# A change to a kernel

A Trainium2 kernel in raw Bass. Each change is traced through the code before it is run; then its result is given, and at the end why.

## The inputs

From the reference program:

~~~python
D_MODEL = 1024
BATCH = 1
SEQ = 256
DEPTH = 2
GRID_W = 64
CTX_LEN = 256
ROPE_THETA = 10000.0
NORM_EPS = 1e-6
SUBLN_EPS = 1e-5
LN_EPS = 1e-5
Q_BLOCK = 128
A_GROUPS = 8
A_WIDTH = D_MODEL // 2
A_GROUP_DIM = A_WIDTH // A_GROUPS
A_CHUNK = 128
B_HEADS = 4
B_HEAD_DIM = 64
B_V_DIM = 2 * B_HEAD_DIM
B_WIDTH = B_HEADS * B_V_DIM
B_QK = B_HEADS * 2 * B_HEAD_DIM
EVEN_IN = 3 * A_WIDTH + 2 * B_QK + 2 * B_WIDTH
EVEN_MIX = A_WIDTH + B_WIDTH
EVEN_SPLITS = (A_WIDTH, 2 * A_WIDTH, 3 * A_WIDTH, 3 * A_WIDTH + B_QK,
               3 * A_WIDTH + 2 * B_QK, 3 * A_WIDTH + 2 * B_QK + B_WIDTH)
C_HEADS = 8
C_NOPE = 128
C_ROPE = 64
C_V = 128
C_Q_RANK = 256
C_KV_RANK = 128
C_WIDTH = C_HEADS * C_V
ODD_IN = C_Q_RANK + C_KV_RANK + C_ROPE + C_WIDTH
ODD_SPLITS = (C_Q_RANK, C_Q_RANK + C_KV_RANK, C_Q_RANK + C_KV_RANK + C_ROPE)
N_EVEN = (DEPTH + 1) // 2
N_ODD = DEPTH // 2
F32 = jnp.float32
GLA_HEADS = 4
GLA_VW = D_MODEL // 2
GLA_DV = GLA_VW // GLA_HEADS
GLA_LORA = 16
def setup_inputs(seed=0):
    out = dict(first_inputs(seed))
    for name, value in second_inputs(seed + 1).items():
        if name != "x":
            out[name + "_2"] = value
    return out
def setup_inputs(seed=0):
    import zlib
    import numpy as np
    out = dict(_drawn_inputs(seed))
    spreads = {}
    factors = {'norm_w': 4.775,
     'ada_b': 3.534,
     'a_bs': 7.172,
     'a_ln_w': 7.886,
     'a_ln_b': 8.0,
     'b_lq1': 4.838,
     'b_lk1': 2.781,
     'b_lq2': 200.0,
     'b_lk2': 4.395,
     'b_subln_w': 6.906,
     'c_q_norm_w': 8.0,
     'c_kv_norm_w': 8.0,
     'gla_a_b_2': 4.827,
     'gla_norm_g_2': 4.761,
     'rwkv_w2_2': 8.0,
     'rwkv_a0_2': 3.099,
     'rwkv_k_k_2': 3.323,
     'rwkv_lnx_g_2': 2.803,
     'rwkv_lnx_b_2': 4.949}
    for name, (base, spread) in spreads.items():
        noise = np.random.default_rng([zlib.crc32(name.encode()), seed]).standard_normal(out[name].shape)
        drawn = base * np.exp(spread * noise) if base else spread * noise
        out[name] = __import__('jax').numpy.asarray(drawn.astype(out[name].dtype))
    for name, factor in factors.items():
        out[name] = (out[name] * factor).astype(out[name].dtype)
    return out
~~~

## The kernel

This version passes the check below. Parts that the changes do not touch are left out, as marked.

~~~python
import math
from contextlib import ExitStack, contextmanager
import numpy as np
import concourse.bass as bass
from concourse import mybir
F32 = mybir.dt.float32
F32R = mybir.dt.float32r
BF16 = mybir.dt.bfloat16
U32 = mybir.dt.uint32
ALU = mybir.AluOpType
ACT = mybir.ActivationFunctionType
AX_X = mybir.AxisListType.X
P = 128
D = 1024
KC = D // P
T = 256
TC = 512
SLOT = 2048
SLOTS = 4
WB = SLOT // KC
PARTS = 4
PART = SLOT // PARTS
BANK = 512
BANKS = 8
A_W, A_G = 512, 8
B_H, B_D, B_V = 4, 64, 128
C_H, C_N, C_R, C_V, C_Q, C_KV = 8, 128, 64, 128, 256, 128
G_H, G_K, G_V, G_LORA, G_TAU = 4, 64, 128, 16, 16.0
# ... lines 29 to 49 left out
def constants():
    i = np.arange(P)
    tiles = lambda a: np.concatenate([a[:P], a[P:]], -1)
    parts = {
        "ident": np.eye(P),
        "ones": np.ones((P, P)),
        "headones": (i[:, None] // 64 == i[None, :] // 64) * 1.0,
# ... lines 57 to 62 stand in the diff
    parts["axcos"], parts["axsin"] = tiles(ca), tiles(sa)
    c, s = rope_tables(S_D)
    parts["cosA"], parts["sinA"] = tiles(c), tiles(s)
    c, s = rope_tables(I_D)
    parts["cosI"], parts["sinI"] = tiles(c), tiles(s)
# ... lines 68 to 71 left out
    at, off = {}, 0
    for name, a in parts.items():
        at[name] = (off, a.shape[1])
        off += a.shape[1]
    return np.concatenate(list(parts.values()), 1).astype(np.float32), at
def masks():
# ... lines 78 to 80 left out
    parts = {"before": chunk & (a < b), "upto": chunk & (a <= b)}
# ... lines 82 to 87 left out
    at, off = {}, 0
    for name, x in parts.items():
        at[name] = (off, x.shape[1])
        off += x.shape[1]
    return np.concatenate(list(parts.values()), 1).astype(np.uint32), at
CONST, CONST_AT = constants()
# ... lines 94 to 104 left out
ROW_AT, _o = {}, 0
for _n, _w in ROWS:
    ROW_AT[_n] = (_o, _w)
    _o += _w
NROWS = _o
class Steps:
    def __init__(self, sem):
        self.sem, self.n = sem, 0
    def step(self, ins):
        ins.then_inc(self.sem, 1)
        self.n += 1
        return self.n
    def settle(self, eng, n=None):
        eng.wait_ge(self.sem, self.n if n is None else n)
def spread(ap, axis, n):
    a = ap.unsqueeze(axis)
    shape = list(a.shape)
    shape[axis] = n
    return a.broadcast_to(shape)
class Core:
    def __init__(self, nc, ctx, dram):
# ... lines 126 to 128 left out
        self.ident = self.sb("ident", [P, P])
        self.cols = self.sb("cols", [P, COLS2])
        self.ring = [self.sb(f"ring{s}", [P, SLOT]) for s in range(SLOTS)]
        self.bank = [ctx.enter_context(nc.psum_tensor(f"bank{b}", [P, BANK], F32)) for b in range(BANKS)]
        self.landed = [self.sem(f"weights_landed{s}") for s in range(SLOTS)]
        self.filled = self.sem("bank_filled")
        self.drained = {"act": self.sem("act_drained"), "dve": self.sem("dve_drained")}
        self.nfilled = 0
        self.hi = [self.sb(f"w_hi{i}", [P, PART], F32R) for i in range(PARTS)]
        self.lo = [self.sb(f"w_lo{i}", [P, PART], F32R) for i in range(PARTS)]
        self.hi_ready, self.lo_ready, self.consumed = self.sem("w_hi_ready"), self.sem("w_lo_ready"), self.sem("w_consumed")
        self.nparts = 0
        self.split_ahead = 0
        self.ndrained = {"act": 0, "dve": 0}
# ... lines 143 to 148 left out
        self.free_at = []
        self.fed = 0
        self.taken = 0
    def sb(self, name, shape, dt=F32):
        self.made[name] = self.made.get(name, 0) + 1
        if self.made[name] > 1:
            name = f"{name}_{self.made[name]}"
        return self.ctx.enter_context(self.nc.sbuf_tensor(name, shape, dt))
# ... lines 157 to 162 left out
    def sem(self, name):
        return self.whole.enter_context(self.nc.semaphore(name))
    def col(self, name, i=0, n=1):
        o = COL_AT[name][0] + i
        return self.cols[:, o:o + n] if o < COLS2 else self.cols1[:, o - COLS2:o - COLS2 + n]
    def feed(self, sync, count):
        end = min(len(self.plan), self.taken_before + count + SLOTS)
        while self.fed < end:
            b = self.fed
            if b >= SLOTS:
                sync.wait_ge(*self.free_at[b - SLOTS])
            src, n = self.plan[b]
# ... lines 175 to 177 left out
            sync.dma_start(dst, src).then_inc(self.landed[b % SLOTS], 16)
            self.fed += 1
    def ask_root(self, dve, x, scale, eps, src=None):
        dve.tensor_scalar(x, x if src is None else src, scale, eps, ALU.mult, ALU.add).then_inc(self.radicand, 1)
# ... lines 182 to 191 left out
    def take(self, pe):
        b = self.taken
        pe.wait_ge(self.landed[b % SLOTS], 16 * (b // SLOTS + 1))
# ... lines 195 to 198 left out
class Fills:
    def __init__(self, k, owners):
        self.k, self.owners = k, owners
        self.base = k.nfilled
        self.dbase = dict(k.ndrained)
        seen = dict(self.dbase)
        self.count = []
        for o in owners:
            seen[o] += 1
            self.count.append((o, seen[o]))
        k.ndrained.update(seen)
    def bank(self, n):
        return self.k.bank[n % BANKS]
    def wait_free(self, pe, n):
        if n >= BANKS:
            owner, count = self.count[n - BANKS]
            pe.wait_ge(self.k.drained[owner], count)
    def wait_drained(self, eng, n):
        owner, count = self.count[n]
        eng.wait_ge(self.k.drained[owner], count)
    def fill(self, ins):
        ins.then_inc(self.k.filled, 1)
        self.k.nfilled += 1
    def wait_full(self, eng, n):
        eng.wait_ge(self.k.filled, self.base + n + 1)
# ... lines 224 to 246 stand in the diff
        act.wait_ge(k.landed[b % SLOTS], 16 * (b // SLOTS + 1))
        if g >= PARTS:
            act.wait_ge(k.consumed, g - PARTS + 1)
        act.activation(k.hi[g % PARTS][:, 0:n], src, ACT.Copy).then_inc(k.hi_ready, 1)
    def low(self, eng, h):
# ... lines 252 to 254 left out
        src, n = self.source(h)
        eng.wait_ge(k.hi_ready, g + 1)
        eng.tensor_tensor(k.lo[g % PARTS][:, 0:n], src, k.hi[g % PARTS][:, 0:n].bitcast(F32), ALU.subtract).then_inc(k.lo_ready, 1)
    def parts(self, pe, h):
        k, g, w = self.k, self.h0 + h, self.widths[h // PARTS]
        pe.wait_ge(k.hi_ready, g + 1)
        pe.wait_ge(k.lo_ready, g + 1)
# ... lines 262 to 265 left out
    def wait_done(self, eng, h):
        eng.wait_ge(self.k.consumed, self.h0 + h + 1)
class Ahead:
    def __init__(self, k):
        self.split = Split(k, [k.plan[k.taken][1] // KC], ahead=True)
        k.split_ahead = PARTS
    def high(self, act):
        for h in range(PARTS):
            self.split.high(act, h)
# ... lines 275 to 293 stand in the diff
        def _(pe):
            if norm:
                norm.tensor(pe)
            for b in range(n):
# ... lines 298 to 303 stand in the diff
                    w = split.parts(pe, PARTS * b + part)
                    if norm and b == 0:
                        norm.wait_chunk(pe, KC // PARTS * (part + 1) - 1)
                    for i, (kind, arg) in enumerate(outs(b)):
# ... lines 308 to 322 left out
        def program(name, eng):
            act, low = name == "act", name == low_on
            if norm and act:
                norm.squares(eng)
            for b in range(-1, n):
                for h in range(PARTS * (b + 1), PARTS * (b + 2)):
                    if h < PARTS * n and act:
                        split.high(eng, h)
                    if h < PARTS * n and low:
                        split.low(eng, h)
                if norm and b == -1 and name != "pool":
                    (norm.scalar if act else norm.vector)(eng)
                if b >= 0 and name != "pool":
                    for i in range(len(outs(b))):
# ... lines 337 to 342 stand in the diff
        def _(act):
            program("act", act)
        @block.vector
# ... lines 346 to 348 left out
        def _(pool):
            program("pool", pool)
        @block.sync
# ... lines 352 to 358 stand in the diff
    if kind == "act":
        return eng.activation(dst, src, func)
    return eng.tensor_copy(dst, src)
def plan_columns(k, w, c0, c1):
    for c in range(c0, c1, WB):
        n = min(WB, c1 - c)
        k.plan.append((w.rearrange("(k p) n -> p k n", p=P)[:, :, c:c + n], KC * n))
def setup(k):
    nc, d = k.nc, k.d
    k.h = k.sb("residual", [P, KC, TC])
    k.ones = k.sb("ones", [P, P])
    k.cols1 = k.sb("cols1", [P, NCOLS - COLS2])
    loaded = k.sem("setup_loaded")
    with nc.Block() as block:
# ... lines 373 to 379 left out
        def _(act):
            o = CONST_AT["ident"][0]
            act.dma_start(k.ident[:, :], d["const"][:, o:o + P]).then_inc(loaded, 16)
            o = CONST_AT["ones"][0]
            act.dma_start(k.ones[:, :], d["const"][:, o:o + P]).then_inc(loaded, 16)
# ... lines 385 to 398 stand in the diff
            @block.scalar
            def _(act):
                k.act.step(act.activation(cond[:, :, :].rearrange("p k c -> p (k c)"), k.col("cond", 0, 16), ACT.Silu))
                k.act.settle(act)
                act.activation(parts[:, :, 0:2], cond[:, :, :], ACT.Copy).then_inc(ready, 1)
                for h in range(PARTS * n):
# ... lines 405 to 411 stand in the diff
                pe.wait_ge(ready, 2)
                for b in range(n):
                    if 2 <= b < KC + 2:
                        rms.sum(pe, b - 2)
                    if b >= MOD_BANKS:
                        pe.wait_ge(k.drained["dve"], k.ndrained["dve"] + b - MOD_BANKS + 1)
                    for part in range(PARTS):
                        hi, lo = split.parts(pe, PARTS * b + part)
                        for c in range(KC // PARTS):
                            cc = KC // PARTS * part + c
                            pe.matmul(k.bank[b % MOD_BANKS][0:4, 0:WB], parts[:, cc, :], hi[:, c, :], start=(cc == 0), stop=False,
                                      skip_group_check=True)
# ... lines 424 to 438 stand in the diff
                    if b < n:
                        for part in range(PARTS):
# ... lines 441 to 465 stand in the diff
        self.squared, self.summed, self.scaled, self.rounded, self.ready = (
            k.sem(f"{s}_{layer}") for s in ("squared", "summed", "scaled", "rounded", "normed"))
        self.rstd = rstd[:, 0:tokens]
    def square(self, act, c):
        act.activation(self.work[:, c, 0:self.tokens], self.k.h[:, c, 0:self.tokens], ACT.Square).then_inc(self.squared, 1)
    def sum(self, pe, c):
        pe.wait_ge(self.squared, c + 1)
        mm = pe.matmul(self.k.bank[7][:, 0:self.tokens], self.k.ones[:, :], self.work[:, c, 0:self.tokens], start=(c == 0), stop=(c == KC - 1))
        if c == KC - 1:
            mm.then_inc(self.summed, 1)
    def stats(self, dve):
        k = self.k
        dve.wait_ge(self.summed, 1)
        k.ask_root(dve, self.rstd, 1.0 / D, 1e-6, k.bank[7][:, 0:self.tokens])
# ... lines 480 to 486 stand in the diff
            k.root(act, self.rstd)
        done = []
        for c in range(KC + 1):
            if c < KC:
# ... lines 491 to 494 left out
                else:
                    for s in range(self.tokens // T):
                        o = self.work[:, c, s * T:s * T + T]
                        k.act.step(act.activation(o, o, ACT.Identity, bias=k.mod[:, self.layer, c, s:s + 1],
                                                  scale=k.mod[:, self.layer, 8 + c, s:s + 1]))
                done.append(k.act.n)
            if c >= 1:
                k.act.settle(act, done[c - 1])
                act.activation(self.out[0][:, c - 1, 0:self.tokens], self.work[:, c - 1, 0:self.tokens], ACT.Copy).then_inc(self.rounded, 1)
    def vector(self, dve):
        k, n = self.k, self.tokens
# ... lines 506 to 511 stand in the diff
            if c >= 2:
                dve.wait_ge(self.rounded, c - 1)
                dve.tensor_tensor(lo[:, c - 2, 0:n], self.work[:, c - 2, 0:n], hi[:, c - 2, 0:n].bitcast(F32), ALU.subtract).then_inc(self.ready, 1)
    def wait_chunk(self, pe, c):
        pe.wait_ge(self.ready, c + 1)
def alone(k, norm):
    with k.nc.Block() as block:
        k.begin()
        ahead = Ahead(k)
# ... lines 521 to 537 left out
class EarlySquares:
    def __init__(self, k, rms, name):
        self.k, self.rms = k, rms
        n = rms.tokens
        self.sq, self.acc = k.sb(f"sq_{name}", [P, 2, n]), k.sb(f"sq_acc_{name}", [P, n])
        self.squared, self.added = k.sem(f"chunks_squared_{name}"), k.sem(f"squares_added_{name}")
    def begin(self, counts, loaded, n_loaded):
        self.steps = self.k.dve.n
        self.drained = [c["dve"] for c in counts]
    def tensor(self, pe, b):
        if b < KC // 2:
            return
        k, bank = self.k, self.k.bank[7][:, 0:self.rms.tokens]
        pe.wait_ge(self.added, KC - 3)
        pe.matmul(bank, k.ones[:, :], self.acc[:, :], start=True, stop=False)
        for j in range(2):
            pe.wait_ge(self.squared, KC - 1 + j)
            mm = pe.matmul(bank, k.ones[:, :], self.sq[:, j, :], start=False, stop=j == 1)
        mm.then_inc(self.rms.summed, 1)
    def scalar(self, act, b):
        k, n = self.k, self.rms.tokens
        act.wait_ge(k.dve.sem, self.steps + n // T * (b + 1))
        act.wait_ge(k.drained["dve"], self.drained[b])
        if b:
            act.wait_ge(self.added, 2 * b - 1)
        for j in range(2):
            act.activation(self.sq[:, j, :], k.h[:, 2 * b + j, 0:n], ACT.Square).then_inc(self.squared, 1)
    def vector(self, dve, b):
        if b == KC // 2 - 1:
            return
        dve.wait_ge(self.squared, 2 * b + 2)
        if b == 0:
            dve.tensor_tensor(self.acc[:, :], self.sq[:, 0, :], self.sq[:, 1, :], ALU.add).then_inc(self.added, 1)
        else:
            for j in range(2):
                dve.wait_ge(self.added, 2 * b - 1 + j)
                dve.tensor_tensor(self.acc[:, :], self.acc[:, :], self.sq[:, j, :], ALU.add).then_inc(self.added, 1)
    def gpsimd(self, pool, b):
        pass
class Totals:
    def __init__(self, k, name):
        self.k = k
        self.acc = k.small_f32[:, KC * T:(KC + 2) * T].rearrange("p (c t) -> p c t", c=2)
        self.summed, self.added = k.sem(f"ln_totals_{name}"), k.sem(f"pairs_added_{name}")
    def begin(self, counts, loaded, n_loaded):
        self.counts = counts
    def tensor(self, pe, b):
        if b < KC // 2:
            return
        k = self.k
        pe.wait_ge(self.added, 2)
        for j in range(2):
            pe.matmul(k.bank[6][:, 0:T], k.ones[:, :], self.acc[:, j, :], start=j == 0, stop=False)
        pe.wait_ge(k.drained["dve"], self.counts[b - 1]["dve"])
        for j in range(2):
            mm = pe.matmul(k.bank[6][:, 0:T], k.ones[:, :], k.y[:, KC - 2 + j, :], start=False, stop=j == 1)
        mm.then_inc(self.summed, 1)
    def scalar(self, act, b):
        pass
    def vector(self, dve, b):
        k, y = self.k, self.k.y
        if b < KC // 2 - 1:
            at = slice(2 * b + 2, 2 * b + 4)
            k.dve.step(dve.tensor_tensor(y[:, at, :], k.xh[:, at, :].bitcast(F32), k.xl[:, at, :].bitcast(F32), ALU.add))
        if b in (1, 2):
            dve.wait_ge(k.drained["dve"], self.counts[b]["dve"])
            if b == 2:
                dve.wait_ge(self.added, 1)
            dve.tensor_tensor(self.acc, y[:, 0:2, :] if b == 1 else self.acc, y[:, 2 * b:2 * b + 2, :], ALU.add).then_inc(self.added, 1)
    def gpsimd(self, pool, b):
        pass
def project_out(k, src, tokens, update, name, beside):
    per = 2 if tokens == T else 1
    outs = [("feature", [(0, P), (P, 2 * P)])] if per == 2 else [("feature", [(0, P)]), ("feature", [(P, 2 * P)])]
    project(k, src, tokens, [WB] * (D // WB), lambda b: outs,
            lambda kind, eng, b, i, bank: update(eng, 2 * b + i, bank), lambda b, i: "dve", beside=beside)
def to_feature_major(k, jobs, name, project_next=False):
# ... lines 615 to 617 left out
    with nc.Block() as block:
        k.begin()
        ahead = Ahead(k) if project_next else None
        fills = Fills(k, ["dve" if pairs else ("act", "dve")[n % 2] for n in range(len(jobs))])
        def views(n):
            dst = jobs[n][1][0] if pairs else jobs[n][1]
            src = fills.bank(n)[0:dst.shape[0], 0:len(jobs[n][0]) * P]
# ... lines 625 to 634 left out
        def _(act):
            if ahead:
                ahead.high(act)
            for n in range(0, len(jobs), 1 if pairs else 2):
                fills.wait_full(act, n)
                if pairs:
                    act.activation(jobs[n][1][0], views(n), ACT.Copy).then_inc(highs, 1)
                else:
                    fills.drain(n, act.activation(jobs[n][1], views(n), ACT.Copy))
        @block.vector
        def _(dve):
            for n in range(0 if pairs else 1, len(jobs), 1 if pairs else 2):
                fills.wait_full(dve, n)
                if pairs:
                    dve.wait_ge(highs, n + 1)
                    fills.drain(n, dve.tensor_tensor(jobs[n][1][1], views(n), jobs[n][1][0].bitcast(F32), ALU.subtract))
# ... lines 651 to 659 left out
def rope_axial(eng, k, x, cos, sin, heads, tmp, S=None):
    S = S or k.pool
# ... lines 662 to 666 left out
    for s in range(2):
        for e in range(2):
            S.step(eng.tensor_tensor(t4[:, :, s, e, :], x4[:, :, s, 1 - e, :], spread(s4[:, s, e, :], 1, heads), ALU.mult))
    S.settle(eng)
    x3, t3 = x.rearrange("p (h d) -> p h d", h=heads), tmp.rearrange("p (h d) -> p h d", h=heads)
# ... lines 672 to 684 stand in the diff
        self.rms = rms
        self.k, self.proj, self.wsT, self.row, self.const, self.mix, self.lam = k, proj, wsT, row, const, mix, lam
        self.tmp = mix[:, 0, A_W:2 * A_W]
        self.vn = mix[:, 1:3, A_W:2 * A_W]
        self.lprod = mix[:, 3, A_W:A_W + 2 * B_D]
        self.stats = k.sb("stats", [P, 4, 6])
        self.mean = k.sb("mean", [P, 4, 2])
        self.rstd = k.sb("rstd", [P, 4])
        self.lsum = k.sb("lsum", [P, 2])
        self.normed, self.mixed, self.gated, self.lams = (k.sem(n) for n in ("v_normed", "v_mixed", "gated", "lambda_sums"))
    def begin(self, counts, loaded, n_loaded):
        self.counts, self.loaded, self.n_loaded = counts, loaded, n_loaded
# ... lines 697 to 710 left out
    def scalar(self, act, b):
        if b == 4:
            act.wait_ge(self.lams, 1)
            act.activation(self.lsum[:, :], self.lsum[:, :], ACT.Exp).then_inc(self.lams, 1)
            self.k.root(act, self.rstd[:, :])
    def gpsimd(self, pool, b):
        if b < 10:
            return
        k = self.k
        m, c0 = (b - 10) // 2, (3 * A_W, 4 * A_W)[b % 2]
        pool.wait_ge(self.loaded, self.n_loaded)
        pool.wait_ge(k.drained["dve"], self.counts[9]["dve"])
        cos, sin = self.const("axcos")[:, m * B_D:m * B_D + B_D], self.const("axsin")[:, m * B_D:m * B_D + B_D]
        rope_axial(pool, k, self.proj[:, m, c0:c0 + 512], cos, sin, 2 * B_H, self.tmp)
        k.pool.settle(pool)
    def norm(self, dve, m):
        S, x = self.k.dve, self.vn[:, m % 2, :]
# ... lines 728 to 733 left out
        dve.tensor_tensor(x, x, self.row("a_ln_b"), ALU.add).then_inc(self.normed, 1)
    def gate(self, dve, m):
        S, out = self.k.dve, self.mix[:, m, 0:A_W]
# ... lines 737 to 748 left out
    def vector(self, dve, b):
        k, S = self.k, self.k.dve
        if b == 4:
            dve.wait_ge(self.loaded, self.n_loaded)
            dve.wait_ge(self.rms.ready, KC)
# ... lines 754 to 756 left out
            dve.wait_ge(k.drained["act"], self.counts[3]["act"])
# ... lines 758 to 781 left out
def diff_attention(k, proj, qT, kT, row, nlam, mix):
# ... lines 783 to 794 left out
    combined, turned, turned_out = k.sem("combined"), k.sem("turned"), k.sem("turned_out")
    mixed, squared, finished = k.sem("attended"), k.sem("out_squared"), k.sem("finished")
    keys = lambda m: (0, TC) if m < 2 else (T, TC)
    with nc.Block() as block:
# ... lines 799 to 839 left out
        def _(act):
            for u in range(n_units + 4):
                if u < n_units:
# ... lines 843 to 846 left out
                    for j in range(2):
                        act.activation(prob[:, u % 3, j, 0:b - a], k.bank[4 * (u % 2) + j][:, 0:b - a], ACT.Exp,
                                       bias=mx[:, u % 3, j:j + 1], scale=B_D ** -0.5,
# ... lines 850 to 913 left out
def attention(k, units, n_keys, scores_of, value_of, scale, bias_of, store, name):
# ... lines 915 to 922 left out
    normed, turned, turned_out = k.sem(f"normed_{name}"), k.sem(f"turned_{name}"), k.sem(f"turned_out_{name}")
    mixed, stored = k.sem(f"attended_{name}"), k.sem(f"stored_{name}")
    bank = lambda u: k.bank[(0, 1, 6, 7)[u % 4]][:, 0:n_keys]
    with nc.Block() as block:
        k.begin()
        ahead = Ahead(k)
# ... lines 929 to 971 left out
        def _(dve):
            S = k.dve
            for u in range(N + 4):
                if u < N:
# ... lines 976 to 979 left out
                    if bias_of is not None:
# ... lines 981 to 985 left out
                        src = prob[:, u % 3, :]
# ... lines 987 to 1006 left out
def odd_project(k, xn, cq, ckv, zT, norm):
    def outs(b):
# ... lines 1009 to 1011 left out
    def store(name, eng, b, i, bank):
# ... lines 1013 to 1055 left out
def odd_queries(k, cqT, ckvT, qnT, qr, knT, v):
    nc = k.nc
    with nc.Block() as block:
# ... lines 1059 to 1105 left out
        def _(act):
            for n in range(0, len(jobs), 2):
                dst, src = piece(n)
                fills.wait_full(act, n)
                fills.drain(n, act.activation(dst, src, ACT.Copy))
        @block.vector
        def _(dve):
            for n in range(1, len(jobs), 2):
                dst, src = piece(n)
                fills.wait_full(dve, n)
                fills.drain(n, dve.tensor_copy(dst, src))
# ... lines 1117 to 1136 left out
def load(k, name, pairs):
    nc = k.nc
    loaded = k.sem(f"loaded_{name}")
    with nc.Block() as block:
# ... lines 1141 to 1145 left out
        def _(act):
            for dst, src in pairs:
                act.dma_start(dst, src).then_inc(loaded, 16)
            act.wait_ge(loaded, 16 * len(pairs))
def first_block(k):
    nc, d = k.nc, k.d
    h = k.h
    def residual(layer):
        def update(dve, n, bank):
            for s in range(2):
                c, o, which = (n, h[:, n, s * T:s * T + T], s) if layer == 0 else (n + s, h[:, n + s, 0:T], 0)
                ins = dve.scalar_tensor_tensor(out=o, in0=bank[:, s * T:s * T + T], scalar=k.mod[:, layer, 16 + c, which:which + 1],
                                               in1=o, op0=ALU.mult, op1=ALU.add)
                if s == 0:
                    k.dve.step(ins)
# ... lines 1161 to 1176 stand in the diff
            modulation(k, rms)
            with k.room():
                proj = k.sb("proj", [P, 4, 7 * A_W])
# ... lines 1180 to 1186 stand in the diff
                for c0, dst in ((3 * A_W, qT), (4 * A_W, kT)):
                    for m in range(4):
                        jobs.append(([proj[:, m, c0 + P * f:c0 + P * f + P] for f in range(4)], dst[:, :, m * P:m * P + P]))
                to_feature_major(k, jobs, "even_qk")
# ... lines 1191 to 1196 left out
            rms = RmsNorm(k, 1, TC, rstd, "sums")
            project_out(k, mixT, TC, residual(0), "even", EarlySquares(k, rms, "even"))
        with k.room():
# ... lines 1200 to 1202 left out
            with k.room():
                xn = k.sb("xn1_hi", [P, KC, TC], F32R), k.sb("xn1_lo", [P, KC, TC], F32R)
# ... lines 1205 to 1230 left out
            def store(dve, unit, bank):
# ... lines 1232 to 1243 left out
            rms = RmsNorm(k, None, T, rstd, "sums", (k.xh, k.xl))
# ... lines 1245 to 1249 left out
class LayerNorm:
    def __init__(self, k, g, b, name, work, totalled):
        self.k, self.g, self.b, self.totalled = k, g, b, totalled
        self.y = k.y
        self.work, self.mean, self.rstd = work[:, 0:KC, :], work[:, KC, :], work[:, KC + 1, :]
        if not k.norms:
            k.ln_sems = [k.sem(s) for s in ("ln_summed", "ln_centred", "ln_squared", "ln_scaled", "ln_rounded", "ln_ready")]
        self.summed, self.centred, self.squared, self.scaled, self.rounded, self.ready = k.ln_sems
        self.before, self.chunks = k.norms, KC * k.norms
        k.norms += 1
    def tensor(self, pe):
        k = self.k
        for c in range(KC):
            pe.wait_ge(self.squared, self.chunks + c + 1)
            mm = pe.matmul(k.bank[7][:, 0:T], k.ones[:, :], self.work[:, c, :], start=(c == 0), stop=(c == KC - 1))
        mm.then_inc(self.summed, 1)
# ... lines 1266 to 1289 left out
        k, S = self.k, self.k.dve
# ... lines 1291 to 1315 left out
def recurrent_project(k, b, loads, beside):
    whole = [("feature", [(0, P), (P, 2 * P)])]
    kinds = {"lora": [("feature", [(64, 160), (0, 64)])], "gal": [("feature", [(0, G_LORA)])], "raw": whole, "gq": whole, "gk": whole,
             "gv": [("token", 0), ("token", 1)], "gg": [("token", 0), ("token", 1)]}
    def store(kind, eng, blk, i, bank):
        name = RECURRENT[blk][0]
        both = bank[:, :].rearrange("p (a t) -> p a t", a=2)
# ... lines 1323 to 1332 left out
    project(k, (k.xh, k.xl), T, [n for _, n in RECURRENT], lambda blk: kinds[RECURRENT[blk][0]], store,
            lambda blk, i: "dve" if blk < 2 else "act", loads=loads, beside=beside)
class Preparation:
    def __init__(self, k, b, const):
        self.k, self.b, self.const = k, b, const
        self.shifted, self.lora, self.low, self.gates, self.logs, self.scans, self.cums, self.exps, self.norm_sq, self.norm_sum = (
            k.sem(n) for n in ("lora_shifted", "lora_ready", "low_rank_done", "gates_ready", "gla_logs", "gla_scans", "decay_sums",
                               "exps", "kk_squared", "kk_summed"))
    def begin(self, counts, loaded, n_loaded):
        self.counts, self.loaded, self.n_loaded = counts, loaded, n_loaded
# ... lines 1343 to 1405 left out
    def gpsimd(self, pool, blk):
        pass
    def shift(self, dve, c0, c1):
        k, S, x, d = self.k, self.k.dve, self.b["raw"], self.b["shift"]
# ... lines 1410 to 1417 left out
        k, b, S, const = self.k, self.b, self.k.dve, self.const
# ... lines 1419 to 1497 left out
            S.step(dve.scalar_tensor_tensor(out=A(b["at"]), in0=A(kk), scalar=-1.0, in1=A(b["la"]), op0=ALU.mult, op1=ALU.mult))
# ... lines 1499 to 1511 left out
    kinds = [("XT", "bt", "at", "joinT1", 8), ("LT", "bt", "at", "before", 8), ("X", "at", "bt", "join1", 8),
             ("MakT", "kt", "at", "before", 8), ("MrbT", "bt", "rt", "upto", 8), ("MrkT", "kt", "rt", "upto", 8),
             ("AT", "gki", "gqi", "upto", 4)]
# ... lines 1515 to 1559 left out
    for _ in levels:
# ... lines 1561 to 1613 left out
    outs, outs_out = k.sem("chunk_outputs"), k.sem("chunk_outputs_drained")
    rows = lambda h: slice(64 * (h % 2), 64 * (h % 2) + 64)
# ... lines 1616 to 1701 left out
                S.step(dve.tensor_tensor(b["S"][:, :, :], b["S"][:, :, :], spread(b["gdec"][:, :, last], 2, P), ALU.mult))
                S.settle(dve)
                dve.wait_ge(s3, 2 * c + 1)
                dve.tensor_tensor(b["S"][:, :, :], b["S"][:, :, :], k.bank[5][:, 0:2 * P].rearrange("p (f e) -> p f e", f=2),
                                  ALU.add).then_inc(s3_out, 1)
# ... lines 1707 to 1777 left out
        y, xh, xl = k.y[:, n:n + 2, :], k.xh[:, n:n + 2, :].bitcast(F32), k.xl[:, n:n + 2, :].bitcast(F32)
# ... lines 1779 to 1799 left out
        const = lambda name: cpart[:, P + 2:P + 2 + T]
# ... lines 1801 to 1804 left out
        mix = k.sb("mix2", [P, 2, D])
# ... lines 1806 to 1891 left out
    def __init__(self, k, b, const, norm, work):
        self.k, self.b, self.const, self.norm = k, b, const, norm
        flat = work.rearrange("p c t -> p (c t)")
        self.relu = flat[:, 0:6 * T].rearrange("p (n m t) -> p n m t", n=3, m=2)
        self.tmp, self.tmp_pool = flat[:, 6 * T:8 * T], flat[:, 8 * T:10 * T]
        self.best = k.sb("best8", [P, 2, 8])
        self.rotated, self.turned, self.turned_out, self.scored, self.rectified, self.used, self.q_pool, self.q_dve, self.q_turned = (
            k.sem(n) for n in ("index_rotated", "index_turned", "index_turned_out", "index_scored", "rectified", "relu_used",
                               "q_rotated_pool", "q_rotated_dve", "q_turned"))
    def begin(self, counts, loaded, n_loaded):
        self.counts, self.loaded, self.n_loaded = counts, loaded, n_loaded
    def bank(self, n):
        return self.k.bank[(2, 6, 7, 3)[n % 4]]
# ... lines 1905 to 1949 left out
        src = bank[:, 0:cols]
# ... lines 1951 to 1977 left out
    def gpsimd(self, pool, blk):
        if blk != 6:
            return
        b, const = self.b, self.const
        pool.wait_ge(self.loaded, self.n_loaded)
        pool.wait_ge(self.norm.ready, self.norm.chunks + KC)
        pool.wait_ge(self.k.drained["act"], self.counts[4]["act"])
        rotate_halves(pool, self.k.pool, b["q"][:, :, 0:WB], 2, const("cosA"), const("sinA"), self.tmp_pool, self.q_pool)
# ... lines 1986 to 1998 left out
        S, const, best = self.k.dve, self.const, self.best
        score, bias = self.b["score"], self.b["bias"]
# ... lines 2001 to 2005 left out
        for _ in range(TOPK // 8):
# ... lines 2007 to 2019 left out
        k, b, const, S = self.k, self.b, self.const, self.k.dve
# ... lines 2021 to 2090 left out
STEPS = ROUND * PAIR
POOL_ROUNDS = 5
HALF_J = P_N // 2
GROUP = 4
# ... lines 2095 to 2104 left out
class Peer:
    def __init__(self, k, layer, hidden, qT, keys, iota):
        self.k, self.layer, self.hidden, self.qT, self.keys = k, layer, hidden, qT, keys
# ... lines 2108 to 2125 left out
        at = 0
# ... lines 2127 to 2151 left out
        self.b0, self.h0 = k.taken, k.nparts
# ... lines 2153 to 2158 left out
        slot = (self.b0 + s) % SLOTS
# ... lines 2160 to 2165 left out
        slot = (self.b0 + s) % SLOTS
# ... lines 2167 to 2316 left out
        k, S = self.k, self.k.dve
# ... lines 2318 to 2366 left out
        S, gate = self.k.dve, self.gate
# ... lines 2368 to 2374 left out
        k, S = self.k, self.k.dve
# ... lines 2376 to 2389 left out
        at = bass.ds(r * (STEPS * GROUP) + n * GROUP, GROUP)
# ... lines 2391 to 2428 left out
    def vector(self, dve):
# ... lines 2430 to 2468 left out
        for q in range(KC // 2):
            at = slice(2 * q, 2 * q + 2)
# ... lines 2471 to 2473 left out
        for q in range(KC // 2):
            at = slice(2 * q, 2 * q + 2)
            dve.scalar_tensor_tensor(out=y[:, at, :], in0=y[:, at, :], scalar=DN_ALPHA,
                                     in1=k.bank[q][:, :].rearrange("p (c t) -> p c t", c=2), op0=ALU.mult, op1=ALU.add).then_inc(self.updated, 1)
    def gpsimd(self, pool):
        with pool.Fori(0, POOL_ROUNDS) as r:
            for s in range(ROUND):
                for q in range(PARTS):
                    self.low(pool, r, s, q)
        pool.wait_ge(self.applied, 2 * HALF_J)
        pool.memset(self.k.ones, 1.0).then_inc(self.ones_ready, 1)
    def load_slot(self, sync, side, r, s, j):
        k = self.k
        slot = (self.b0 + s) % SLOTS
# ... lines 2488 to 2506 left out
        norm = LayerNorm(k, ("mix_g", 8 * layer), ("mix_b", 8 * layer), f"mix{layer}", view(HALF_J, KC + 2), totalled)
# ... lines 2508 to 2533 left out
    for c0, c1 in recurrent_columns():
# ... lines 2535 to 2538 left out
    for c0, c1 in ((kw, end), (qi, kw), (kv, qi), (q, kv)):
# ... lines 2540 to 2542 left out
def second_block(k, out):
# ... lines 2544 to 2547 left out
    k.ones = k.small_f32[:, SMALL // 2 - P:SMALL // 2]
# ... lines 2549 to 2552 left out
    norm = LayerNorm(k, ("ffn_g", 8), ("ffn_b", 8), "ffn1", k.sb("ln_work", [P, KC + 2, T]), totalled)
    stored = k.sem("out_stored")
    with nc.Block() as block:
# ... lines 2556 to 2567 left out
        def _(sync):
            for c in range(0, KC, 2):
                sync.wait_ge(norm.rounded, norm.chunks + c + 2)
                sync.dma_start(out.rearrange("(k p) t -> p k t", p=P)[:, c:c + 2, :], norm.work[:, c:c + 2, :]).then_inc(stored, 16)
# ... lines 2572 to 2580 stand in the diff
    plan_columns(k, d["odd_w_in"], C_Q + C_KV + C_R, C_Q + C_KV + C_R + D)
    for g in range(2):
        k.plan.append((d["c_wq_b"].rearrange("(k p) n -> p k n", p=P)[:, :, 768 * g:768 * g + 768], 2 * 768))
    k.plan.append((d["c_wkv_b"], SLOT))
# ... lines 2585 to 2591 left out
        k.xh, k.xl = k.sb("x_hi", [P, KC, T], F32R), k.sb("x_lo", [P, KC, T], F32R)
# ... lines 2593 to 2637 left out
~~~

## The check

Each version is built for the chip and then run in the instruction-level simulator with its race detector on. The run must end, and the outputs must be finite and agree with the reference within bounds. A version can fail by a data race, a semaphore race, a deadlock, NaN or inf, wrong values, a read of memory that it has not written, or a refusal by the build. The simulator fills memory that was never written with NaN and refuses most reads of bytes that still belong to an earlier tile.

## Change 1, to the kernel above

~~~diff
--- before.py
+++ after.py
@@ -57,6 +57,7 @@
         "iota": np.tile(i, (P, 1)) * 1.0,
         "iota16": np.tile(np.arange(16), (P, 1)) * 1.0,
         "headsel": (i[:, None] // 64 == np.arange(2)[None, :]) * 1.0,
+        "modsel": ((i[:, None] % 32 // 4 == np.arange(16)[None, :] // 2) & (i[:, None] % 2 == np.arange(16)[None, :] % 2)) * 1.0,
         "within": np.tile((np.arange(T) % CH != 0) * 1.0, (P, 1)),
     }
     ca, sa = axial_tables()
@@ -224,23 +225,30 @@
     def drain(self, n, ins):
         ins.then_inc(self.k.drained[self.owners[n]], 1)
 class Split:
-    def __init__(self, k, widths, ahead=False):
+    def __init__(self, k, widths, ahead=False, between=None):
         self.k, self.widths = k, widths
-        self.b0, self.h0 = k.taken, k.nparts
+        self.h0 = k.nparts
+        self.slots = [k.taken + b for b in range(len(widths))]
         self.done_before = 0
         if ahead:
             return
-        k.taken += len(widths)
         k.nparts += PARTS * len(widths)
-        k.free_at += [(k.lo_ready, self.h0 + PARTS * (b + 1)) for b in range(len(widths))]
+        freed = [(k.lo_ready, self.h0 + PARTS * (b + 1)) for b in range(len(widths))]
+        if between:
+            self.slots = [k.taken + b for b in between.blocks]
+            between.split, between.slots = self, [k.taken + b for b in between.own]
+            order = sorted(zip(between.blocks + between.own, freed + between.freed()))
+            freed = [at for _, at in order]
+        k.taken += len(freed)
+        k.free_at += freed
         self.done_before = k.split_ahead
         k.split_ahead = 0
     def source(self, h):
-        b = self.b0 + h // PARTS
+        b = self.slots[h // PARTS]
         n = self.widths[h // PARTS] * KC // PARTS
         return self.k.ring[b % SLOTS][:, (h % PARTS) * n:(h % PARTS) * n + n], n
     def high(self, act, h):
-        k, b, g = self.k, self.b0 + h // PARTS, self.h0 + h
+        k, b, g = self.k, self.slots[h // PARTS], self.h0 + h
         if h < self.done_before:
             return
         src, n = self.source(h)
@@ -275,19 +283,21 @@
     def low(self, pool):
         for h in range(PARTS):
             self.split.low(pool, h)
-def project(k, x, tokens, widths, outs, store, owner, low_on="pool", norm=None, loads=(), beside=None):
+def project(k, x, tokens, widths, outs, store, owner, low_on="pool", norm=None, loads=(), beside=None, between=None):
     nc = k.nc
     n = len(widths)
     loaded = k.sem(f"loaded{k.taken}") if loads else None
     with nc.Block() as block:
         k.begin()
-        split = Split(k, widths)
+        split = Split(k, widths, between=between)
         counts, seen = [], dict(k.ndrained)
         for b in range(n):
             for i in range(len(outs(b))):
                 seen[owner(b, i)] += 1
             counts.append(dict(seen))
         k.ndrained.update(seen)
+        if between:
+            between.counts = counts
         if beside:
             beside.begin(counts, loaded, 16 * len(loads))
         @block.tensor
@@ -298,6 +308,8 @@
                 if b >= 2:
                     for name in ("act", "dve"):
                         pe.wait_ge(k.drained[name], counts[b - 2][name])
+                if between:
+                    between.tensor(pe, b)
                 if beside:
                     beside.tensor(pe, b)
                 for part in range(PARTS):
@@ -337,6 +349,8 @@
                         if owner(b, i) == name:
                             split.wait_done(eng, PARTS * b + PARTS - 1)
                             store(name, eng, b, i, k.bank[4 * (b % 2) + i]).then_inc(k.drained[name], 1)
+                if between and b >= 0:
+                    {"act": between.scalar, "dve": between.vector, "pool": between.gpsimd}[name](eng, b)
                 if beside and b >= 0:
                     {"act": beside.scalar, "dve": beside.vector, "pool": beside.gpsimd}[name](eng, b)
         @block.scalar
@@ -352,7 +366,7 @@
         def _(sync):
             for dst, src in loads:
                 sync.dma_start(dst, src).then_inc(loaded, 16)
-            k.feed(sync, n)
+            k.feed(sync, n + (len(between.own) if between else 0))
             if loads:
                 sync.wait_ge(loaded, 16 * len(loads))
 def copy(kind, eng, dst, src, func=ACT.Copy):
@@ -385,14 +399,18 @@
             act.dma_start(k.h[:, :, 0:T], d["xT"].rearrange("(k p) t -> p k t", p=P)).then_inc(loaded, 16)
             act.dma_start(k.h[:, :, T:TC], d["ctxT"].rearrange("(k p) t -> p k t", p=P)).then_inc(loaded, 16)
             act.wait_ge(loaded, 96)
+def weigh_scale(k, dve, layer):
+    scale = k.mod[:, layer, 8:16, :]
+    k.dve.step(dve.scalar_tensor_tensor(out=scale, in0=scale, scalar=1.0, in1=spread(k.col("norm_w", 8 * layer, 8), 2, 2),
+                                        op0=ALU.add, op1=ALU.mult))
 def modulation(k, rms):
     nc = k.nc
-    n = 24
+    n = 12
+    parts = k.padded[:, :, 28:32]
     with k.room():
         cond = k.sb("silu_cond", [P, KC, 2])
-        parts = k.sb("cond_parts", [P, KC, 4], F32R)
         rowed = k.sb("mod_rows", [4, n, WB])
-        ready, turned = k.sem("cond_ready"), k.sem("mod_turned")
+        ready, turned = k.sem("cond_ready"), k.mod_turned
         with nc.Block() as block:
             k.begin()
             split = Split(k, [WB] * n)
@@ -405,7 +423,7 @@
                     split.high(act, h)
                     if h % PARTS == PARTS - 1 and 1 <= h // PARTS <= KC:
                         rms.square(act, h // PARTS - 1)
-                    if h == PARTS * (KC + 4) - 1:
+                    if h == PARTS * (KC + 3) - 1:
                         k.root(act, rms.rstd)
             @block.tensor
             def _(pe):
@@ -424,15 +442,16 @@
                             mm = pe.matmul(k.bank[b % MOD_BANKS][0:2, 0:WB], parts[:, cc, 0:2], lo[:, c, :], start=False,
                                            stop=(cc == KC - 1), skip_group_check=True)
                         split.done(mm)
-                for layer in range(2):
-                    pe.wait_ge(k.drained["dve"], k.ndrained["dve"] + 12 * (layer + 1))
-                    for f in range(24):
-                        mm = pe.transpose(k.bank[layer][:, 4 * f:4 * f + 4], rowed[:, 12 * layer + f // 2, (f % 2) * P:(f % 2) * P + P],
-                                          k.ident[0:4, 0:4])
-                    mm.then_inc(turned, 1)
+                pe.wait_ge(k.drained["dve"], k.ndrained["dve"] + n)
+                for f in range(24):
+                    mm = pe.transpose(k.bank[0][:, 4 * f:4 * f + 4], rowed[:, f // 2, (f % 2) * P:(f % 2) * P + P], k.ident[0:4, 0:4])
+                mm.then_inc(turned, 1)
             @block.vector
             def _(dve):
                 S = k.dve
+                for c0 in (0, PADDED // 2 + 2):
+                    S.step(dve.tensor_scalar(k.padded[:, :, c0:c0 + 28], spread(k.ones[:, 0:28], 1, KC), 0.0, None, ALU.mult))
+                S.settle(dve)
                 dve.wait_ge(ready, 1)
                 dve.tensor_tensor(parts[:, :, 2:4], cond[:, :, :], parts[:, :, 0:2].bitcast(F32), ALU.subtract).then_inc(ready, 1)
                 for b in range(n + 1):
@@ -441,25 +460,77 @@
                             split.low(dve, PARTS * b + part)
                     if b >= 1:
                         split.wait_done(dve, PARTS * b - 1)
-                        if b == KC + 3:
+                        if b == KC + 2:
                             rms.stats(dve)
                         dve.tensor_copy(rowed[:, b - 1, :], k.bank[(b - 1) % MOD_BANKS][0:4, 0:WB]).then_inc(k.drained["dve"], 1)
-                for layer in range(2):
-                    dve.wait_ge(turned, layer + 1)
-                    bank = k.bank[layer][:, 0:96].rearrange("p (f q c) -> p f q c", q=2, c=2)
-                    mod = k.mod[:, layer, :, :]
-                    S.step(dve.tensor_tensor(mod, bank[:, :, 0, :], spread(k.col("ada_b", 24 * layer, 24), 2, 2), ALU.add))
-                    S.settle(dve)
-                    S.step(dve.tensor_tensor(mod, mod, bank[:, :, 1, :], ALU.add))
-                    S.settle(dve)
-                    scale = k.mod[:, layer, 8:16, :]
-                    S.step(dve.scalar_tensor_tensor(out=scale, in0=scale, scalar=1.0, in1=spread(k.col("norm_w", 8 * layer, 8), 2, 2),
-                                                    op0=ALU.add, op1=ALU.mult))
+                dve.wait_ge(turned, 1)
+                bank = k.bank[0][:, 0:96].rearrange("p (f q c) -> p f q c", q=2, c=2)
+                mod = k.mod[:, 0, :, :]
+                S.step(dve.tensor_tensor(mod, bank[:, :, 0, :], spread(k.col("ada_b", 0, 24), 2, 2), ALU.add))
+                S.settle(dve)
+                S.step(dve.tensor_tensor(mod, mod, bank[:, :, 1, :], ALU.add))
+                S.settle(dve)
+                weigh_scale(k, dve, 0)
             @block.sync
             def _(sync):
                 k.feed(sync, n)
         k.ndrained["dve"] += n
 MOD_BANKS = BANKS - 1
+PADDED = 60
+class Deferred:
+    COUNT = 12
+    def __init__(self, k):
+        self.k = k
+        self.blocks = [0, 1] + [2 * b - 1 for b in range(2, self.COUNT + 2)]
+        self.own = [2 * j + 2 for j in range(self.COUNT)]
+        self.hi, self.lo = k.xh, k.xl
+        self.high, self.low, self.summed, self.kept = (k.sem(n) for n in ("ada_high", "ada_low", "ada_summed", "ada_kept"))
+    def freed(self):
+        return [(self.low, j + 1) for j in range(self.COUNT)]
+    def source(self, j):
+        return self.k.ring[self.slots[j] % SLOTS][:, :].rearrange("p (k n) -> p k n", k=KC)
+    def bank(self, j):
+        return self.k.bank[4 * (j % 2) + 3][0:32, WB:2 * WB]
+    def tensor(self, pe, b):
+        j = b - 2
+        if not 0 <= j < self.COUNT:
+            return
+        k = self.k
+        pe.wait_ge(self.low, j + 1)
+        if j >= 2:
+            pe.wait_ge(self.kept, j - 1)
+        at = 28 - 4 * (j % 8)
+        for c in range(KC):
+            for q, w in enumerate((self.hi, self.lo)):
+                mm = pe.matmul(self.bank(j), k.padded[:, c, at:at + 32], w[:, c, :], start=c == 0 and q == 0, stop=c == KC - 1 and q == 1)
+        mm.then_inc(self.summed, 1)
+    def scalar(self, act, b):
+        if b >= self.COUNT:
+            return
+        k, slot = self.k, self.slots[b]
+        act.wait_ge(k.landed[slot % SLOTS], 16 * (slot // SLOTS + 1))
+        if b:
+            act.wait_ge(self.summed, b)
+        act.activation(self.hi[:, :, :], self.source(b), ACT.Copy).then_inc(self.high, 1)
+    def vector(self, dve, b):
+        j = b - 2
+        if 0 <= j < self.COUNT:
+            self.split.wait_done(dve, PARTS * b + PARTS - 1)
+            dve.wait_ge(self.k.drained["act"], self.counts[b]["act"])
+            rows = self.k.mod_rows[0:32, j // 8, :]
+            if j % 8 == 0:
+                dve.tensor_copy(rows, self.bank(j)).then_inc(self.kept, 1)
+            else:
+                dve.wait_ge(self.kept, j)
+                dve.tensor_tensor(rows, rows, self.bank(j), ALU.add).then_inc(self.kept, 1)
+        if b >= self.COUNT:
+            return
+        dve.wait_ge(self.high, b + 1)
+        if b:
+            dve.wait_ge(self.summed, b)
+        dve.tensor_tensor(self.lo[:, :, :], self.source(b), self.hi[:, :, :].bitcast(F32), ALU.subtract).then_inc(self.low, 1)
+    def gpsimd(self, pool, b):
+        pass
 class RmsNorm:
     def __init__(self, k, layer, tokens, rstd, early, out=None, work=None):
         self.k, self.layer, self.tokens, self.out, self.work, self.early = k, layer, tokens, out, work, early
@@ -480,7 +551,27 @@
     def squares(self, act):
         pass
     def tensor(self, pe):
-        pass
+        if self.layer != 1:
+            return
+        k = self.k
+        for s in range(2):
+            for q in range(2):
+                mm = pe.matmul(k.bank[4][:, 16 * (2 * s + q):16 * (2 * s + q) + 16], k.mod_rows[0:32, s, q * P:q * P + P], k.modsel[0:32, :],
+                               start=True, stop=True)
+        mm.then_inc(k.mod_turned, 1)
+    def modulate(self, dve):
+        k, S = self.k, self.k.dve
+        mod = k.mod[:, 1, :, :]
+        dve.wait_ge(k.mod_turned, 2)
+        bias = spread(k.col("ada_b", 24, 24), 2, 2)
+        for s, n in ((0, 16), (1, 8)):
+            by_half = lambda x: x.rearrange("p (j q) c -> p j q c", q=2)
+            src = k.bank[4][:, 32 * s:32 * s + 32].rearrange("p (q j c) -> p j q c", q=2, c=2)[:, 0:n // 2, :, :]
+            f = slice(16 * s, 16 * s + n)
+            S.step(dve.tensor_tensor(by_half(mod[:, f, :]), src, by_half(bias[:, f, :]), ALU.add))
+        S.settle(dve)
+        weigh_scale(k, dve, 1)
+        S.settle(dve)
     def scalar(self, act):
         k = self.k
         if self.early == "sums":
@@ -506,6 +597,8 @@
         hi, lo = self.out
         if self.early == "sums":
             self.stats(dve)
+        if self.layer == 1:
+            self.modulate(dve)
         for c in range(KC + 2):
             if c < KC:
                 dve.tensor_tensor(self.work[:, c, 0:n], k.h[:, c, 0:n], self.rstd, ALU.mult).then_inc(self.scaled, 1)
@@ -672,13 +765,13 @@
     S.step(eng.tensor_tensor(x3, x3, spread(cos, 1, heads), ALU.mult))
     S.settle(eng)
     S.step(eng.tensor_tensor(x3, x3, t3, ALU.add))
-def even_project(k, xn, proj, norm, beside, loads):
+def even_project(k, xn, proj, norm, beside, loads, between):
     kinds = ["gelu"] * 4 + ["silu"] * 2 + ["copy"] * 6 + ["silu"] * 2
     def store(name, eng, b, i, bank):
         func = {"gelu": ACT.Gelu, "silu": ACT.Silu, "copy": ACT.Copy}[kinds[b]]
         return copy(name, eng, proj[:, i, b * WB:b * WB + WB], bank[:, 0:WB], func)
     project(k, xn, TC, [WB] * 14, lambda b: [("token", m) for m in range(TC // P)], store,
-            lambda b, i: "dve" if kinds[b] == "copy" else "act", norm=norm, beside=beside, loads=loads)
+            lambda b, i: "dve" if kinds[b] == "copy" else "act", norm=norm, beside=beside, loads=loads, between=between)
 SPATIAL_AT = 7
 class SpatialGating:
     def __init__(self, k, proj, wsT, row, const, mix, lam, rms):
@@ -1161,16 +1254,21 @@
             return ins
         return update
     with k.room():
-        rows = k.sb("rows", [P, NROWS])
+        rows = k.sb("rows", [P, ROW_AT["gla_g"][0]])
         consts = k.sb("consts", [P, 2 * 128])
         wsT = k.sb("wsT", [P, A_G, P])
         row = lambda name, n=None: rows[:, ROW_AT[name][0]:ROW_AT[name][0] + (n or ROW_AT[name][1])]
         const = lambda name: consts[:, 0:128] if name == "axcos" else consts[:, 128:256]
         o = CONST_AT["axcos"][0]
-        loads = [(rows[:, :], d["rows"].partition_broadcast(P)), (consts[:, :], d["const"][:, o:o + 256]), (wsT[:, :, :], d["a_wsT"])]
+        loads = [(rows[:, :], d["rows"][0:ROW_AT["gla_g"][0]].partition_broadcast(P)), (consts[:, :], d["const"][:, o:o + 256]), (wsT[:, :, :], d["a_wsT"])]
         nlam = k.sb("nlam", [P, 16])[:, 0:1]
         rstd = k.sb("rms_rstd", [P, TC])
         k.mod = k.sb("mod", [P, 2, 24, 2])
+        k.mod_rows = k.sb("mod_rows1", [P, 2, WB])
+        k.mod_turned = k.sem("mod_turned")
+        k.padded = k.sb("cond_parts", [P, KC, PADDED], F32R)
+        k.modsel = k.sb("modsel", [P, 16])
+        loads.append((k.modsel[:, :], d["const"][:, CONST_AT["modsel"][0]:CONST_AT["modsel"][0] + 16]))
         with k.room():
             mix = k.sb("mix", [P, 4, D])
             rms = RmsNorm(k, 0, TC, rstd, "stats", work=mix.rearrange("p m n -> p (m n)").rearrange("p (c t) -> p c t", c=KC))
@@ -1180,7 +1278,7 @@
                 with k.room():
                     xn = k.sb("xn_hi", [P, KC, TC], F32R), k.sb("xn_lo", [P, KC, TC], F32R)
                     rms.out = xn
-                    even_project(k, xn, proj, rms, SpatialGating(k, proj, wsT, row, const, mix, nlam, rms), loads)
+                    even_project(k, xn, proj, rms, SpatialGating(k, proj, wsT, row, const, mix, nlam, rms), loads, Deferred(k))
                 qT = k.sb("qT", [P, B_H, TC])
                 kT = k.sb("kT", [P, B_H, TC])
                 jobs = []
@@ -2572,9 +2670,12 @@
             sync.wait_ge(stored, 16 * (KC // 2))
 def plan_weights(k):
     d = k.d
-    for layer in range(2):
-        plan_columns(k, d["ada_w"][layer], 0, 3 * D)
-    plan_columns(k, d["even_w_in"], 0, 7 * A_W)
+    plan_columns(k, d["ada_w"][0], 0, 3 * D)
+    plan_columns(k, d["even_w_in"], 0, WB)
+    for b in range(1, 14):
+        plan_columns(k, d["even_w_in"], WB * b, WB * b + WB)
+        if b <= Deferred.COUNT:
+            plan_columns(k, d["ada_w"][1], WB * b - WB, WB * b)
     plan_columns(k, d["even_w_out"], 0, D)
     plan_columns(k, d["odd_w_in"], 0, C_Q)
     plan_columns(k, d["odd_w_in"], C_Q, C_Q + C_KV + C_R)
~~~

### Trace

1. Hunks in order.
- `constants()`: new 16-column `modsel` between `headsel` and `within`; later offsets shift by 16.
- `Split`: `slots` list, `between` interleaving of `k.free_at`, `k.taken`.
- `project`: `between` hooks on PE, ACT, DVE, Pool; feed count grows.
- `modulation`: n 24 to 12, `parts` inside `k.padded`, zero padding, one transpose group in bank 0, root and stats one block earlier.
- `Deferred`: `k.xh`, `k.xl`, banks 3 and 7 columns 256:512, semaphores `ada_*`, `k.mod_rows`.
- `RmsNorm`: matmuls into bank 4, `modulate` on DVE, `mod_turned` to 2.
- `even_project` passes `between`. `first_block`: shorter `rows`, new tiles and a load. `plan_weights`: interleaved order.

2. Does the plan order match the indices? After 12 blocks of `ada_w[0]` comes e0, then e1, a0, e2, a1, ..., e12, a11, e13. Relative places: e0=0, e1=1, a0=2, e2=3, a1=4, a11=24, e13=25. `blocks` gives 0, 1, then `2 * b - 1` = 3..25, 14 entries; `own` gives `2 * j + 2` = 2..24, 12 entries. They cover 0..25 once. `sorted(zip(...))` has distinct first keys, so semaphores are never compared. Feed count 14+12=26 equals the growth of `k.taken`.

3. Can a ring slot be reloaded early? e_b is freed by `lo_ready`, whose low waits `hi_ready`. a_j is freed by `(self.low, j + 1)`; that subtract waits `self.high` >= j+1, so ACT's source read is finished. Both readers are covered.

4. Can the new chain deadlock? Trip b=0: ACT makes high e1, stores block 0, waits for a0, writes hi. DVE waits high 1, writes lo, low=1. Trip b=1: ACT waits `summed` 1, which PE raises at the head of its trip 2 (j=0, waits low 1 and drained `counts[0]`); PE reaches it after e1, whose parts come from trip 0. Middle, b=6: ACT waits summed 6, PE trip 7, j=5, needs low 6 (DVE trip 5) and kept 4 (DVE trip 5, j=3). PE's hook precedes `beside.tensor(7)`, so the spatial wait is not in front of it. Last feeding trip b=11: ACT waits summed 11 from PE trip 12, j=10, needing low 11 from DVE trip 10. At trips 12 and 13 `b >= self.COUNT` returns; PE trip 13 takes j=11 with low 12 from DVE trip 11. Slots: a_b (place 2b+2) needs place 2b-2 = a_{b-2} freed, done; e_{b+1} needs e_{b-1} low, done by Pool. No cycle appears.

5. Are hi and lo reused safely? ACT rewrites hi after `summed` >= b, and summed b follows low b, so both the matmuls and DVE's subtraction have read hi. DVE rewrites lo after the same wait. `k.xh` and `k.xl` are [P, 8, 256] F32R, matching the [8, 256] view. They are created at the later printed line in the main function; its call order relative to `first_block` is left out, but `first_block` already names `(k.xh, k.xl)`.

6. Does bank 3/7 hold two accumulation groups open at once? PE trip b runs all 16 deferred matmuls to stop=True, then block b's own matmuls with columns 0:256. By the Trainium skill's PSUM page a start clears bits over the bank, never data, so the finished sum at 256:512 stays. DVE reads it after `wait_done(4b+3)` and `drained["act"]` >= `counts[b]["act"]`: neither PE nor ACT's store is in the bank. PE returns at b+2 after both drained counts and `kept` >= j-1; for j=2 that is kept 1, the read of j=0. In the intervening trip PE uses the other four banks. The project's own accesses are ordered.

7. Could the spatial gating occupy the same upper half? Its `tensor` lines 697 to 710 are left out, and so are the gate reads. Nothing printed shows which upper columns it takes; this stays an exposure, not a finding.

8. Are the values placed rightly? `at = 28 - 4 * (j % 8)` ranges 28..0, at+32 at most 60. Condition columns 28..31 become output rows 4(j%8)..+3; other rows are multiplied by zeros. Padding writes cover 0:28 and 32:60, and `S.settle` precedes the second `ready`, which PE waits for. j=0 and j=8 copy all 32 rows, so nothing unwritten is added to. For half 1, j=8..11, rows 16..31 are zeros. The read-modify-write waits `kept` >= j, closing the same-engine DVE hazard that the Trainium skill's VectorE page warns of.

9. `modsel` row i, column r is one where i%32//4 == r//2 and i%2 == r%2, so column 2t+c sums high and low condition rows of chunk t. Matmul shapes: lhsT [32,128], rhs [32,16], out [128,16] at 16(2s+q). For s=0 columns 0..31 read as (q j c), j=8; feature 2j+q in `mod[:, 0:16]`. For s=1, j 0..3, features 16..23. Element counts 8·2·2=32 and 4·2·2=16 match. The operand needs three free dims, one PSUM input only: legal.

10. Is bank 4 ordered in the odd projection? PE writes it at the start of the block; DVE waits `mod_turned` 2 (one from modulation, one here), reads, settles, then produces `scaled`, and after it `ready`. Block 1, the first user of bank 4, comes after block 0's `wait_chunk` of chunk 7, hence after the read. ACT's use of `k.mod[:, 1]` follows `scaled`; its exact wait is in left-out lines. `weigh_scale` follows a settle and is settled itself. `mod_rows` and `modsel` are in the outer room, still open; the sync queue waited for 16·4 of the loads.

11. Modulation with n=12: squares finish at block 8, PE's last sum at b=9, `rms.stats` at DVE b=10 after low 10; root on ACT after h=43, block 10's last high. DVE does not need a later high before stats, so this order is free. Rows copied: 12 drains, PE waits 12, transposes f=0..23 read `rowed[:, 0..11]`. Bank 0's last user, block 7, is drained by then. `ndrained` grows by 12.

12. Constants: named offsets adapt. The second block has `cpart[:, P + 2:P + 2 + T]`, a packing of P, 2, T. Would one contiguous DMA from `headsel` feed the last 2+T columns? Then the 16 inserted columns would displace `within` and give wrong values. The loading lines are left out, so this remains open. Likewise `rows` cut at `gla_g`: all printed first-block names are `a_ln_b` and its like; the `ROWS` list is hidden.

13. Space: additions are 1920 + 2048 + 64 bytes per partition, against smaller `rowed`, the old `parts` of 128 bytes, and the shortened `rows`; no total can be formed.

14. Weighing: no printed line gives a fault. The riskiest new access is DVE's read of bank 3/7 upper half, closed by `wait_done(PARTS * b + PARTS - 1)` with the `drained["act"]` wait. Remaining exposure is the hidden load of `within`, then the hidden spatial columns. The forecast is that the check passes.

Verdict before the run: it passes the check (chance of passing: 72 in 100).

### Result

The version passed the check.

## Why change 1 passed

A near version failed with a data race:

~~~text
PsumBankConflict: PSUM bank conflict (core 0): DVE READ(bank3) and the earlier PE WRITE(bank3) both use PSUM bank 3, partitions 0-31, and nothing orders them: the earlier instruction is PE instruction #456 and engine DVE is only synchronized with PE instructions through #432.
Prior Instruction I-1009 :  PE Matmult out=[dt.float32@bank3_set:[[512, 128], [1, 256]]] in=[dt.float32r@w_lo0_set+256:[[512, 128], [1, 256]], dt.float32r@xn_hi_set+896:[[4096, 128], [1, 128]]] start_tensor_calc=False stop_tensor_calc=False tile_size=(128, 128) tile_position=(0, 0)  update:S[w_consumed]++1
[cut]
~~~

From that version to this one:

~~~diff
--- before.py
+++ after.py
@@ -237,5 +237,5 @@
         if between:
             self.slots = [k.taken + b for b in between.blocks]
-            between.slots = [k.taken + b for b in between.own]
+            between.split, between.slots = self, [k.taken + b for b in between.own]
             order = sorted(zip(between.blocks + between.own, freed + between.freed()))
             freed = [at for _, at in order]
@@ -297,4 +297,6 @@
             counts.append(dict(seen))
         k.ndrained.update(seen)
+        if between:
+            between.counts = counts
         if beside:
             beside.begin(counts, loaded, 16 * len(loads))
@@ -514,5 +516,6 @@
         j = b - 2
         if 0 <= j < self.COUNT:
-            dve.wait_ge(self.summed, j + 1)
+            self.split.wait_done(dve, PARTS * b + PARTS - 1)
+            dve.wait_ge(self.k.drained["act"], self.counts[b]["act"])
             rows = self.k.mod_rows[0:32, j // 8, :]
             if j % 8 == 0:
~~~

The easiest place to break is the deferred sum in bank 3 or 7. `Deferred.bank` puts it in columns 256:512, while block b's token-3 output uses columns 0:256 of the same bank. After the deferred matmuls, with only `beside.tensor(pe, b)` between, PE starts block b's own.

The near version had DVE wait only on `self.summed, j + 1`, which covers the deferred matmuls and nothing after them. Its message names a PE Matmult writing bank3 with 256 columns, reading `w_lo0_set+256` and `xn_hi_set+896`, and updating `w_consumed`. Offset 896 is chunk 1 (512) plus 384, or token tile 3: the last matmul of a block's first part. The block is likely b=2, with DVE reading j=0. Disjoint columns do not help. The message counts a whole bank over partitions 0-31, and the Trainium skill's PSUM page makes bank × quadrant the unit of collision.

Here `self.split.wait_done(dve, PARTS * b + PARTS - 1)` holds DVE until all four parts of block b are consumed. The wait on `self.counts[b]["act"]` then covers ACT's store reading that bank. `between.split` and `between.counts` supply both objects. PE returns to the bank at b+2, after the drained counts and `kept` >= j-1. For b=4 that is `kept` 1, the read of j=0.

The trace in hindsight. The forecast was right. Step 6 decided it: it named both waits, the shared bank and PE's return at b+2, and step 14 ranked that read first. Recounted: 14+12=26 ring entries, 16 deferred matmuls, `at` from 28 to 0, 32 and 16 elements in `modulate`, and 1920, 2048 and 64 added bytes. Steps 7, 12 and 13 were left open on unprinted lines: the spatial gating's bank columns, the load behind `cpart`, the cut `rows`, and the space total. Step 10 left ACT's wait before its read of `k.mod` to unprinted lines too. The pass settles these for the check in the simulator. Whether the chip runs clean is not run.

To carry over. When a second result is parked in unused columns of a PSUM bank, check that its reader is ordered against every other engine's access to that bank × quadrant, including matmuls issued after the one that produced the result, and not only after its own sum.
